# A change to a kernel

A Trainium2 kernel in Tile. Each change is traced through the code before it is run; then its result is given, and at the end why.

## The inputs

From the reference program:

~~~python
D_MODEL = 1024
BATCH = 1
SEQ = 2048
DEPTH = 1
HEAD_DIM = 64
ATT_HEADS = 8
ATT_KV_HEADS = 2
ATT_GROUP = ATT_HEADS // ATT_KV_HEADS
ATT_WIDTH = ATT_HEADS * HEAD_DIM
KV_WIDTH = ATT_KV_HEADS * HEAD_DIM
WINDOW = 128
BLOCK = 128
RWKV_HEADS = 8
RWKV_WIDTH = RWKV_HEADS * HEAD_DIM
DECAY_LORA = 64
AAA_LORA = 64
MV_LORA = 32
GATE_LORA = 128
MIX_WIDTH = ATT_WIDTH + RWKV_WIDTH
ATT_IN = ATT_WIDTH + 2 * KV_WIDTH
RWKV_IN_SIZES = (RWKV_WIDTH, RWKV_WIDTH, RWKV_WIDTH, DECAY_LORA, AAA_LORA, GATE_LORA)
SHIFT_WIDTH = sum(RWKV_IN_SIZES)
IN_WIDTH = ATT_IN + SHIFT_WIDTH
D_FF = 2816
CONV_WIDTH = 3
RMS_EPS = 1e-5
LNX_EPS = 64e-5
NEG_INF = -1e30
kernel_name = "hymba_swa_sink_alibi_rwkv7_convglu"
_first_inputs = setup_inputs
_narrow_inputs = setup_inputs
~~~

## The kernel

This version passes the check below. Parts that the changes do not touch are left out, as marked.

~~~python
import math
from contextlib import ExitStack
import concourse.bass as bass
import concourse.tile as tile
from concourse import mybir
from concourse.bass import ds
from concourse.masks import make_identity
from concourse._compat import with_exitstack
F32 = mybir.dt.float32
F32R = mybir.dt.float32r
AF = mybir.ActivationFunctionType
ALU = mybir.AluOpType
# ... lines 13 to 15 left out
P = 128
T = 2048
D = 1024
NK = D // P
BLK = 512
# ... lines 21 to 37 left out
def hybrid_trunk_kernel(
    ctx: ExitStack,
    tc: tile.TileContext,
    x, norm1_g, w_in, attn_sinks, shift_mu, w0, w2, a0, a2, g2, k_k, k_a, r_k,
    lnx_g, lnx_b, w_out, norm2_g, ffn_w_gate, ffn_w_up, conv_w, conv_b, ffn_w_down,
    final_g, out,
):
# ... lines 45 to 56 left out
    def tr_(**kw):
        in_order("pe", nc.tensor.transpose(**kw))
    def act(*args, **kw):
        in_order("act", nc.scalar.activation(*args, **kw))
# ... lines 61 to 79 left out
    gtt = gordered("tensor_tensor")
    gts = gordered("tensor_scalar")
    gcopy = gordered("tensor_copy")
    gmemset = gordered("memset")
    gsel = gordered("affine_select")
    giota = gordered("iota")
    tt = ordered("tensor_tensor")
    stt = ordered("scalar_tensor_tensor")
    tsc = ordered("tensor_scalar")
    vcopy = ordered("tensor_copy")
    recip = ordered("reciprocal")
    scan = ordered("tensor_tensor_scan")
    ttr = ordered("tensor_tensor_reduce")
    vred = ordered("tensor_reduce")
    vtrans = ordered("transpose")
    def f32(ap):
        return ap.bitcast(F32)
    cpool = ctx.enter_context(tc.tile_pool(name="consts", bufs=1))
    dpool = ctx.enter_context(tc.tile_pool(name="dram", bufs=1, space=DRAM))
    ddpool = ctx.enter_context(tc.tile_pool(name="dram2", bufs=3, space=DRAM))
    catT = dpool.tile([2 * RW, T], F32, name="catT")
    x2d = dpool.tile([T, D], F32, name="x2d")
    hTd = dpool.tile([P, NK, T], F32, name="hTd")
    ident = cpool.tile([P, P], F32, name="ident")
    make_identity(nc, ident)
    mhalf = cpool.tile([P, 8], F32, name="mhalf")
    nc.vector.memset(mhalf, -0.5)
    def dma(**kw):
        i = nc.sync.dma_start(**kw)
        if order.get("prologue", True):
            in_order("sp", i)
    xf = x[0]
    x_t = xf.rearrange("(n p) d -> n p d", p=P)
    cat3 = catT.rearrange("(k p) t -> p k t", p=P)
    w_in3 = w_in[0].rearrange("(k p) c -> p k c", p=P)
    out_t = out[0].rearrange("(n p) d -> n p d", p=P)
    x2_t = x2d.rearrange("(n p) d -> n p d", p=P)
    def rms_scale(pool, xt, sq, name):
        ms = pool.tile([P, 1], F32, tag="ms", name=f"ms_{name}", bufs=4)
        act(sq, xt, AF.Square, scale=1.0 / 32.0, accum_out=ms)
        rs = pool.tile([P, 1], F32, tag="rs", name=f"rs_{name}", bufs=4)
        gts(out=ms, in0=ms, scalar1=RMS_EPS, scalar2=None, op0=ALU.add)
        gtt(out=rs, in0=ms, in1=mhalf[:, 0:1], op=ALU.pow)
        return rs
    def mm3(ps, passes, first=True, last=True):
        n = len(passes)
        for i, (lh, ll, rh, rl) in enumerate(passes):
            mm(out=ps, lhsT=lh, rhs=rh, start=first and i == 0, stop=False)
            mm(out=ps, lhsT=lh, rhs=rl, start=False, stop=False)
            mm(out=ps, lhsT=ll, rhs=rh, start=False, stop=last and i == n - 1)
    with ExitStack() as A:
        acon = A.enter_context(tc.tile_pool(name="acon", bufs=1))
        hp = A.enter_context(tc.tile_pool(name="hp", bufs=1))
        wp = A.enter_context(tc.tile_pool(name="wp", bufs=2))
        sp = A.enter_context(tc.tile_pool(name="sp", bufs=2))
        tp = A.enter_context(tc.tile_pool(name="tp", bufs=1))
        pp = A.enter_context(tc.tile_pool(name="pp", bufs=2))
        ap_ = A.enter_context(tc.tile_pool(name="attn", bufs=1))
        ps_mm = A.enter_context(tc.tile_pool(name="ps_mm", bufs=2, space=PSUM))
        ps_pre = A.enter_context(tc.tile_pool(name="ps_pre", bufs=2, space=PSUM))
        ps_at = A.enter_context(tc.tile_pool(name="ps_at", bufs=2, space=PSUM))
        ps_ch = A.enter_context(tc.tile_pool(name="ps_ch", bufs=1, space=PSUM))
        xs0 = []
        for i in range(2):
            t_ = pp.tile([P, NCH, 2, P], F32, tag="W", name=f"x_{i}").rearrange("p c s t -> p (c s t)")
            xs0 += [t_[:, :D], t_[:, D:]]
        def tmp512(name, dt=F32, n=BLK):
            return tp.tile([P, n], dt, tag="t", name=name, bufs=3)
        def fin512(name):
            return tp.tile([P, BLK], F32, tag="f", name=name, bufs=2)
        def pre(name):
# ... lines 151 to 187 stand in the diff
        ones2 = acon.tile([P, 2], F32, name="ones2")
        onesb = acon.tile([P, P], F32, name="onesb")
        cent = acon.tile([P, P], F32, name="cent")
        rmask = acon.tile([P, NCH, C], mybir.dt.bfloat16, name="rmask")
        cmask = acon.tile([P, 2, C], F32, name="cmask")
        cmb = cmask.rearrange("p s t -> p (s t)").unsqueeze(1)
        qsc = acon.tile([P, 4], F32, name="qsc")
        bias = acon.tile([P, 256], F32, name="bias")
        kTh = acon.tile([P, 5, P], F32R, name="kTh")
        kTl = acon.tile([P, 5, P], F32R, name="kTl")
        vth = acon.tile([P, 5, P], F32R, name="vth")
        vtl = acon.tile([P, 5, P], F32R, name="vtl")
        NE = 3
        Es = [acon.tile([P, NCH, C + 1], F32, name=f"E{i}") for i in range(NE)]
# ... lines 202 to 211 stand in the diff
            ts_(out=w0h, in0=w0h, scalar1=0.5, scalar2=None, op0=ALU.mult)
            ts_(out=a0h, in0=a0h, scalar1=0.5, scalar2=None, op0=ALU.mult)
            ts_(out=nkk, in0=kk_, scalar1=-1.0, scalar2=None, op0=ALU.mult)
            ts_(out=hka, in0=ka_, scalar1=0.5, scalar2=None, op0=ALU.mult)
            ts_(out=oka, in0=ka_, scalar1=-0.5, scalar2=1.0, op0=ALU.mult, op1=ALU.add)
        def mixer_consts():
            nc.vector.memset(ones2, 0.0)
            nc.vector.memset(ones2[0:64, 0:1], 1.0)
            nc.vector.memset(ones2[64:128, 1:2], 1.0)
            nc.vector.memset(onesb, 0.0)
            nc.vector.memset(onesb[0:64, 0:64], 1.0)
            nc.vector.memset(onesb[64:128, 64:128], 1.0)
            stt(out=cent, in0=onesb, scalar=-1.0 / HD, in1=ident, op0=ALU.mult, op1=ALU.add)
            nc.vector.memset(rmask, 1.0)
            nc.vector.memset(rmask[:, :, 0:1], 0.0)
            nc.vector.memset(cmask, 1.0)
            for r in (0, 64):
                for s in (0, 1):
                    gsel(out=cmask[r:r + 64, s, :], in_=cmask[r:r + 64, s, :], pattern=[[1, C]],
                                            compare_op=ALU.is_gt if s == 0 else ALU.is_ge, fill=0.0, base=0,
                                            channel_multiplier=-1)
            for e in Es:
                nc.vector.memset(e[:, :, 0:1], 1.0)
            for t_ in TTs:
                gmemset(t_, 0.0)
            for s_ in state:
                nc.vector.memset(s_, 0.0)
            disti = tmp512("disti", mybir.dt.int32, 256)
            giota(disti, pattern=[[1, 256]], base=-128, channel_multiplier=-1)
            vcopy(out=bias, in_=disti)
            gsel(out=bias, in_=bias, pattern=[[-1, 256]], compare_op=ALU.is_ge,
                                    fill=NEG * 256.0, base=128, channel_multiplier=1)
            gsel(out=bias, in_=bias, pattern=[[1, 256]], compare_op=ALU.is_gt,
                                    fill=NEG * 256.0, base=0, channel_multiplier=-1)
            for j in range(4):
                nc.vector.memset(qsc[0:64, j:j + 1], 0.125 * 2.0 ** (j + 1))
                nc.vector.memset(qsc[64:128, j:j + 1], 0.125 * 2.0 ** (j + 5))
        def rcols(i):
            return [w_in3[:, :, ATT_IN + i * P:ATT_IN + (i + 1) * P]]
        tiles = [["wa", "k0", "r0", "gd", "v0"], ["k1", "r1", "v1", "ak", "av"], ["q0", "k2", "r2", "v2", "q1"],
                 ["k3", "r3", "v3", "q2", "q3"]]
        def wcols(nm):
            if nm in ("wa", "gd"):
                return rcols(12 if nm == "wa" else 13)
            if nm in ("ak", "av"):
                return [w_in3[:, :, 512:640] if nm == "ak" else w_in3[:, :, 640:768]]
            j = int(nm[1])
            if nm[0] == "q":
                return [w_in3[:, :, 64 * j:64 * j + 64], w_in3[:, :, 256 + 64 * j:320 + 64 * j]]
            return rcols({"r": 0, "k": 4, "v": 8}[nm[0]] + j)
        wseq = [(f"{nm}_{b}", wcols(nm)) for b in range(NBLK) for ph in tiles for nm in ph]
        wo_src = [w_out[0, 256 * m:256 * m + 256].rearrange("(k p) d -> p k d", p=P) for m in range(4)]
        wseq += [(f"wo{m}", wo_src[m]) for m in range(1, 4)]
        wseq += [(f"c{i}", [cat3[:, :, i * P:(i + 1) * P]]) for i in range(NOA)]
        wready = []
        wstage = []
        def w_dma():
            if not wseq:
                return
            name, srcs = wseq.pop(0)
            w32 = wp.tile([P, NK, P], F32, tag="w32", name=f"w32_{name}", bufs=2)
            o = 0
            if name[:2] == "wo":
                dma(out=w32.rearrange("p (k a) c -> p k (a c)", k=2), in_=srcs[:, :, 0:BLK])
                srcs = []
            for s in srcs:
                n = s.shape[-1]
                dma(out=w32[:, :, o:o + n], in_=s)
                o += n
            wstage.append((name, w32))
        def w_split(half):
            if wstage and wstage[0][0][:2] == "wo":
                return
            if half == 0:
# ... lines 286 to 288 left out
                wready.append((name, wp.tile([P, NK, P], F32R, tag="wh", name=f"wh_{name}"),
                               wp.tile([P, NK, P], F32R, tag="wl", name=f"wl_{name}")))
# ... lines 291 to 295 left out
            act(wh[:, ks], w32[:, ks], AF.Copy)
            gtt(out=wl[:, ks], in0=w32[:, ks], in1=f32(wh[:, ks]), op=ALU.subtract)
# ... lines 298 to 302 left out
        def defer(us, fn, key=None):
            clk["n"] += 1
            todo.append((clk["t"] + us, clk["n"], fn, key))
# ... lines 306 to 315 left out
        def t_in_proj(F, b, name, done):
            box = {}
            def piece(k):
                def go():
                    if k == 0:
                        nm, box["h"], box["l"] = wready.pop(0)
                        assert nm == f"{name}_{b}", (nm, name, b)
# ... lines 323 to 328 left out
                        box["ps"] = ps_mm.tile([P, BLK], F32, tag="mm", name=f"pin_{name}_{b}")
                    hh, hl = H[b]
                    for kk in (k, k + 1):
                        mm3(box["ps"], [(box["h"][:, kk], box["l"][:, kk], hh[kk], hl[kk])], first=kk == 0, last=kk == NK - 1)
                    if k == NK - 2:
                        done(box["ps"])
                return go
            for k in range(0, NK, 2):
                F.append((1.3, piece(k)))
        def wo_load():
            H["wo"] = sp.tile([P, D], F32, tag="x", name="wo_0", bufs=1)
            dma(out=H["wo"].rearrange("p (k c) -> p k c", k=2), in_=wo_src[0][:, :, 0:BLK])
        def wo_block():
            h_tiles(NBLK)
            def go(m):
# ... lines 344 to 348 left out
                for k in range(2):
                    hh, hl = (t_[2 * m + k] for t_ in H[NBLK])
                    act(hh, v[:, k], AF.Copy)
                    f = tt if k else gtt
                    f(out=hl, in0=v[:, k], in1=f32(hh), op=ALU.subtract)
# ... lines 354 to 360 left out
        def t_oproj(F, i):
            box = {}
            def piece(k):
                def go():
                    if k == 0:
                        need(f"h_{NBLK}")
                        nm, box["h"], box["l"] = wready.pop(0)
                        assert nm == f"c{i}"
                        w_split(0)
                        box["ps"] = ps_mm.tile([P, BLK], F32, tag="mm", name=f"poa_{i}")
                        box["x"] = tmp512(f"xr_{i}")
                        dma(out=box["x"], in_=x_t[i][:, 0:BLK])
# ... lines 373 to 375 left out
                    for kk in (k, k + 1):
                        mm3(box["ps"], [(box["h"][:, kk], box["l"][:, kk], wh_[kk], wl_[kk])], first=kk == 0, last=kk == NK - 1)
                    if k == NK - 2:
                        tt(out=box["x"], in0=box["ps"], in1=box["x"], op=ALU.add)
                        dma(out=x2_t[i][:, 0:BLK], in_=box["x"])
                return go
            for k in range(0, NK, 2):
                F.append((1.3, piece(k)))
        def shift_into(b, i, dst, name, then=None):
            def done(ps):
                tmp = tmp512(f"sh_{name}_{b}")
                act(tmp, ps, AF.Copy, scale=omu[:, i:i + 1])
                act(carry[:, b % 2, i:i + 1], ps[:, BLK - 1:BLK], AF.Copy)
# ... lines 389 to 396 left out
        def ht_load(i):
            if i < 4:
                xt = xs0[i]
            else:
                xt = sp.tile([P, D], F32, tag="x", name=f"x_{i}", bufs=1)
                dma(out=xt, in_=x_t[i])
            junk = tmp512(f"sq_{i}", mybir.dt.bfloat16, D)
# ... lines 404 to 406 left out
        def ht_tr(i, q):
            ps = pre(f"pth_{i}_{q}").rearrange("p (k t) -> p k t", k=4)
            for k in range(4):
                tr_(out=ps[:, k], in_=H["x", i][:, (4 * q + k) * P:(4 * q + k + 1) * P], identity=ident)
            is_ = slice(i * P, (i + 1) * P)
            ht = tmp512(f"ht_{i}_{q}").rearrange("p (k t) -> p k t", k=4)
            for k in range(4):
                act(ht[:, k], ps[:, k], AF.Copy, scale=n1g[:, 4 * q + k:4 * q + k + 1])
            dma(out=hTd[:, 4 * q:4 * q + 4, is_], in_=ht)
        def h_tiles(b):
            H[b] = ([hp.tile([P, BLK], F32R, tag=f"hh{k}", name=f"hh_{b}_{k}") for k in range(NK)],
                    [hp.tile([P, BLK], F32R, tag=f"hl{k}", name=f"hl_{b}_{k}") for k in range(NK)])
        def ht0(q, kk):
            pool, tag = ((ps_pre, "pre"), (ps_at, "at"))[kk % 2]
            ps = pool.tile([P, BLK], F32, tag=tag, name=f"pth_{q}_{kk}")[:, :2 * P]
            ts_ = slice(2 * q * P, 2 * q * P + 2 * P)
            for i in range(2):
                tr_(out=ps[:, i * P:(i + 1) * P], in_=xs0[2 * q + i][:, kk * P:(kk + 1) * P], identity=ident)
            hh, hl = (t_[kk][:, ts_] for t_ in H[0])
            act(hh, ps, AF.Copy, scale=n1g[:, kk:kk + 1])
            stt(out=hl, in0=ps, scalar=n1g[:, kk:kk + 1], in1=f32(hh), op0=ALU.mult, op1=ALU.subtract)
        def h_split(b):
            hh, hl = H[b]
            for k in range(NK):
                def go(k=k):
                    act(hh[k], f32(hl[k]), AF.Copy)
                    if k % 3 == 2:
                        gtt(out=hl[k], in0=f32(hl[k]), in1=f32(hh[k]), op=ALU.subtract)
                    else:
                        defer(0.6, lambda: tt(out=hl[k], in0=f32(hl[k]), in1=f32(hh[k]), op=ALU.subtract), f"h_{b}")
                defer(1.5 + 0.6 * k, go, f"h_{b}")
        def h_block(b):
            h_tiles(b)
            for k in range(NK):
                dma(out=f32(H[b][1][k]), in_=hTd[:, k, b * BLK:(b + 1) * BLK])
            h_split(b)
        def t_block(F, b):
            def wa2(ua):
# ... lines 445 to 447 left out
                act(xh, ua, AF.Copy)
                gtt(out=xl, in0=ua, in1=f32(xh), op=ALU.subtract)
                H[b, "wa"] = (xh, xl)
            def gd2(ug):
                act(ug, ug, AF.Tanh, scale=0.5)
                gts(out=ug, in0=ug, scalar1=0.5, scalar2=0.5, op0=ALU.mult, op1=ALU.add)
                def go():
                    gh = wp.tile([P, BLK], F32R, tag="gh", name=f"gh_{b}")
                    gl = wp.tile([P, BLK], F32R, tag="gl", name=f"gl_{b}")
                    act(gh, ug, AF.Copy)
                    gtt(out=gl, in0=ug, in1=f32(gh), op=ALU.subtract)
                    H[b, "gd"] = (gh, gl)
                defer(1.2, go, f"gd_{b}")
            def wa_done(ps):
                u = tmp512(f"wa_{b}")
                shift_into(b, 12, u, "wa", lambda: wa2(u))(ps)
            def gd_done(ps):
                u = tmp512(f"gd_{b}")
                shift_into(b, 13, u, "gd", lambda: gd2(u))(ps)
            return {"wa": wa_done, "gd": gd_done}
        def t_kv(F, b):
            def ak_done(ps):
# ... lines 470 to 475 left out
                act(kh, ps, AF.Copy)
                defer(0.8, lambda: tt(out=kl, in0=ps, in1=f32(kh), op=ALU.subtract), f"kv_{b}")
            def av_done(ps):
                vc = tmp512(f"vc_{b}")
                act(vc, ps, AF.Copy)
                H[b, "vc"] = vc
            def vtr():
# ... lines 483 to 486 left out
                pt = pre(f"pvt_{b}").rearrange("p (n t) -> p n t", n=4)
                for n in range(4):
                    tr_(out=pt[:, n], in_=H[b, "vc"][:, n * P:(n + 1) * P], identity=ident)
                act(vth[:, 1:], pt, AF.Copy)
                defer(0.8, lambda: tt(out=vtl[:, 1:], in0=pt, in1=f32(vth[:, 1:]), op=ALU.subtract), f"kv_{b}")
# ... lines 492 to 494 left out
        def t_prep(F, n):
# ... lines 496 to 501 left out
            def k_done(ps):
                kT = S["k"] = pp.tile([P, BLK], F32, tag="k", name=f"k_{u}", bufs=1)
                def sq():
                    kk2 = S["kk2"] = tp.tile([P, BLK], F32, tag="n2b", name=f"kk2_{u}")
                    act(kk2, kT, AF.Square, scale=kk_[:, jc])
                shift_into(b, 4 + j, kT, f"k{j}", sq)(ps)
            def pss():
                need(f"k{j}_{b}")
                need(f"k{j}_{b}")
                ps = pre(f"pss_{u}")
                mm(out=ps[0:2, :], lhsT=ones2, rhs=S["kk2"], start=True, stop=True)
                ssb = tmp512(f"ssb_{u}")[0:2]
                act(ssb, ps[0:2, :], AF.Copy)
                nd = ddpool.tile([2, BLK], F32, tag="nd", name=f"nd_{u}")
                dma(out=nd, in_=ssb)
                S["nq"] = tp.tile([P, 8], F32, tag="nq", name=f"nq_{u}")
                dma(out=S["nq"], in_=nd.rearrange("h (q t) -> (h q) t", t=8))
# ... lines 519 to 524 left out
            def norm():
# ... lines 526 to 529 left out
                dma(out=nd2.rearrange("h (q t) -> (h q) t", t=8), in_=nq)
                n2b = S["n2b"] = tp.tile([P, BLK], F32, tag="n2b", name=f"n2b_{u}")
                for hh in range(2):
                    dma(out=n2b[hs[hh]], in_=nd2[hh:hh + 1, :].broadcast_to([64, BLK]))
            def pw_():
# ... lines 535 to 537 left out
                pw = pre(f"pw_{u}")
                mm3(pw, [(lwh[0:64, js], lwl[0:64, js], xh[0:64], xl[0:64])])
                sw = S["En"] = tp.tile([P, BLK], F32, tag="En", name=f"sw_{u}")
# ... lines 541 to 549 left out
            def lora():
                xh, xl = H[b, "wa"]
                pa = pre(f"pa_{u}")
                mm3(pa, [(lwh[64:128, js], lwl[64:128, js], xh[64:128], xl[64:128])])
                BK = tp.tile([P, NCH, 2, C], F32, tag="BK", name=f"BK_{u}")
# ... lines 555 to 558 left out
                am = S["kp"] = tp.tile([P, BLK], F32, tag="am", name=f"am_{u}")
                gts(out=v3(am), in0=at, scalar1=hka[:, jc], scalar2=oka[:, jc], op0=ALU.mult, op1=ALU.add)
                gts(out=at, in0=at, scalar1=0.5, scalar2=0.5, op0=ALU.mult, op1=ALU.add)
            def ew1():
                need(f"k{j}_{b}")
                gtt(out=S["kp"], in0=S["kp"], in1=S["k"], op=ALU.mult)
            def ew2():
                stt(out=S["at"], in0=v3(S["k"]), scalar=kk_[:, jc], in1=S["at"], op0=ALU.mult, op1=ALU.mult)
            def ew3():
# ... lines 568 to 570 left out
                gtt(out=BK[:, :, 1], in0=v3(S["kp"]), in1=v3(S["En"]), op=ALU.mult)
            def ew4():
                gtt(out=S["BK4"][:, :, 0], in0=S["at"], in1=v3(S["En"]), op=ALU.mult)
# ... lines 574 to 580 left out
            S["pss"], S["pw"], S["lora"], S["norm"], S["ew"] = pss, pw_, lora, norm, (ew1, ew2, ew3, ew4, ew5, ew6)
            S["done"] = dict(k=k_done, r=r_done, v=v_done)
        def t_x(F, n):
# ... lines 584 to 594 left out
                        S["SV"] = pp.tile([P, NCH, 2, C], F32, tag="SV", name=f"SV_{u}")
# ... lines 596 to 605 left out
            def pbk(hh):
                def go():
                    BKt, BK = S["BKt"], S["BK"]
                    s, o = hs[hh], hs[1 - hh]
                    pt = v3(pre(f"pbk_{u}_{hh}"))
                    for c in range(NCH):
                        tr_(out=pt[:, c], in_=BK[s, c, :], identity=ident[s, s])
                    if hh == 0:
                        act(BKt[:, :, hh], pt, AF.Copy)
                    else:
                        act(BKt[s, :, hh], pt[o], AF.Copy)
                        act(BKt[o, :, hh], pt[s], AF.Copy)
                return go
            def pb():
                ps = pre(f"pb_{u}")
                mm(out=ps, lhsT=onesb, rhs=S["rk"], start=True, stop=True)
                bv = S["bv"] = tp.tile([P, BLK], F32, tag="bv", name=f"bv_{u}", bufs=2)
                tt(out=bv, in0=ps, in1=S["v"], op=ALU.mult)
            def px(q, hh):
                def go():
# ... lines 626 to 628 left out
                    ps = pre(f"px_{u}_{q}_{hh}").rearrange("p (c t) -> p c t", c=4)
                    for c in range(4):
                        mm(out=ps[:, c], lhsT=S["BK"][s, 4 * q + c, :], rhs=W[s, 4 * q + c, hh, :], start=True, stop=True)
                    tt(out=XB[s, cs, :], in0=ps[0:64], in1=cmb[0:64].broadcast_to([64, 4, P]), op=ALU.mult)
                    act(W[o, cs, hh, :], ps[64:128], AF.Copy)
# ... lines 634 to 636 left out
            def inv_in():
                XB = S["XB"]
                dL = ddpool.tile([2, NCH, 2, 32, 32], F32, tag="dL", name=f"dL_{u}")
                for hh in range(2):
                    for d in range(2):
                        r0 = 64 * hh + 32 * d
                        dma(out=dL[hh, :, d].rearrange("c i t -> i c t"),
                                          in_=XB[r0:r0 + 32, :, 32 * d:32 * d + 32])
                S["LL"] = tp.tile([P, 32, 32], F32, tag="LL", name=f"LL_{u}")
                M = S["M"] = tp.tile([P, 8, 32], F32, tag="M", name=f"M_{u}")
# ... lines 647 to 651 left out
                dma(out=S["LL"], in_=dLf.unsqueeze(0).broadcast_to([4, 32, 32, 32]))
            def pv():
                SV = S["SV"]
                ps = pre(f"pv_{u}").rearrange("p (q h v) -> p q h v", q=4, h=2)
# ... lines 656 to 659 left out
                for e in range(2):
                    for hh in range(2):
                        act(SV4[hs[1 - hh], :, e, hh, :], ps[hs[e], :, hh, :], AF.Copy)
            def subst():
                M, LL = S["M"], S["LL"]
                for i in range(31):
# ... lines 666 to 668 left out
                    def mul(i=i, m=m, w=w, box=box):
                        Mt = tp.tile([P, 96], F32, tag="Mt", name=f"Mt_{u}_{i}")
                        box["m"] = Mt[:, :m * w].rearrange("p (k t) -> p k t", k=m)
                        tt(out=box["m"], in0=M[:, :m, i:i + 1].broadcast_to([P, m, w]),
                           in1=LL[:, i:i + 1, i + 1:].broadcast_to([P, m, w]), op=ALU.mult)
# ... lines 674 to 681 left out
            def inv_out():
                M = S["M"]
                dT = ddpool.tile([2, NCH, 2, 32, 32], F32, tag="dT", name=f"dT_{u}")
                dma(out=dT.rearrange("h c d (k g) t -> g (h c d) k t", g=4), in_=M)
                TT = S["TT"] = TTs[n % 2]
                for hh in range(2):
                    for d in range(2):
                        r0 = 64 * hh + 32 * d
                        dma(out=TT[r0:r0 + 32, :, 32 * d:32 * d + 32],
                                          in_=dT[hh, :, d].rearrange("c i t -> i c t"))
            def merge0():
                S["T11"] = tp.tile([P, NCH, 32], F32, tag="T11", name=f"T11_{u}")
                vtrans(out=S["T11"], in_=S["TT"][:, :, 0:32])
            def merge1():
                TT, XB, T11 = S["TT"], S["XB"], S["T11"]
                ph = pre(f"ph_{u}")[:, 0:256].rearrange("p (c t) -> p c t", c=NCH)
                Hs = S["Hs"] = fin512(f"Hs_{u}")[:, 0:256].rearrange("p (c t) -> p c t", c=NCH)
# ... lines 699 to 702 left out
                for hh in range(2):
                    up = slice(64 * hh + 32, 64 * hh + 64)
                    act(Hs[up], ph[up], AF.Copy)
            def merge2():
                TT, Hs = S["TT"], S["Hs"]
                ph = pre(f"ph2_{u}")[:, 0:256].rearrange("p (c t) -> p c t", c=NCH)
# ... lines 709 to 712 left out
                for hh in range(2):
                    lo = slice(64 * hh, 64 * hh + 32)
                    act(TT[lo, :, 32:64], ph[lo], AF.Copy)
            return dict(writes=writes, pbk=pbk, pb=pb, px=px, inv_in=inv_in, pv=pv, subst=subst, subst_to=subst_to, inv_out=inv_out,
                        merge0=merge0, merge1=merge1, merge2=merge2)
        def chain(n, fill):
# ... lines 719 to 724 left out
            for c in range(NCH):
                pc = ps_ch.tile([P, 3, C], F32, tag="ch", name=f"pc_{u}_{c}")
                Se = tp.tile([P, C], F32, tag="Se", name=f"Se_{u}_{c}", bufs=2)
                Pt = tp.tile([P, C], F32, tag="Pt", name=f"Pt_{u}_{c}", bufs=2)
                eC = E[:, c, C:C + 1]
                for hh, s in enumerate(hs):
                    mm(out=pc[s, 0], lhsT=W[:, c, hh, 0:C], rhs=SV[:, c, hh, :], start=True, stop=True)
                act(Pt, pc[:, 0], AF.Copy)
                def y1(c=c, pY=pY):
                    for hh, s in enumerate(hs):
# ... lines 735 to 737 left out
                for hh, s in enumerate(hs):
                    act(Se[s], SV[s, c, hh, :], AF.Copy, scale=eC[s])
# ... lines 740 to 744 left out
                for hh, s in enumerate(hs):
                    mm(out=pc[s, 1], lhsT=TT[s, c, :], rhs=Pt[s], start=True, stop=True)
                vcopy(out=SV[hs[0], c, 0, :], in_=pc[hs[0], 1])
                act(SV[hs[1], c, 1, :], pc[hs[1], 1], AF.Copy)
                fill()
                for hh, s in enumerate(hs):
                    mm(out=pc[s, 2], lhsT=BKt[:, c, hh, :], rhs=SV[:, c, hh, :], start=True, stop=True)
                if c < NCH - 1:
                    for hh, s in enumerate(hs):
# ... lines 754 to 756 left out
                for hh, s in enumerate(hs):
                    mm(out=pY[s, c], lhsT=XB[s, c, C:2 * C], rhs=SV[s, c, hh, :], start=False, stop=True)
                fill()
            Y = S["Y"] = tp.tile([P, NCH, C], F32, tag="Y", name=f"Y_{u}")
            ysq = fin512(f"ysq_{u}")
            def go0():
                act(Y, pY, AF.Copy)
                act(ysq, pY.rearrange("p c v -> p (c v)"), AF.Square, scale=0.125)
                defer(2.5, go1, f"y_{u}")
            var = tp.tile([P, 8], F32, tag="var", name=f"var_{u}")
            def go1():
                vred(out=var, in_=v3(ysq), axis=AX.X, op=ALU.add)
                gts(out=var, in0=var, scalar1=LNX_EPS, scalar2=None, op0=ALU.add)
                gtt(out=var, in0=var, in1=mhalf, op=ALU.pow)
                defer(1.5, go2, f"y_{u}")
            def go2():
                gtt(out=Y, in0=Y, in1=var.unsqueeze(2).broadcast_to([P, NCH, C]), op=ALU.mult)
            defer(0.1, go0, "ycopy")
        def t_out(n):
# ... lines 776 to 780 left out
            def py(hh):
                def go():
                    if hh == 0:
# ... lines 784 to 786 left out
                        S["yl"] = fin512(f"yl_{u}")
                    yl, s = S["yl"], hs[hh]
                    ps = pre(f"py_{u}_{hh}")
                    for c in range(NCH):
                        tr_(out=ps[0:64, c * C:(c + 1) * C], in_=S["Y"][s, c], identity=ident[s, s])
                    act(yl[s], ps[0:64], AF.Identity, scale=lxg[s, jc], bias=lxb[s, jc])
                    if hh == 1:
                        gtt(out=yl, in0=yl, in1=S["bv"], op=ALU.add)
                return go
            def pg():
# ... lines 797 to 799 left out
                ps = pre(f"pg_{u}")
                mm3(ps, [(lgh[:, js], lgl[:, js], gh, gl)])
                yo = fin512(f"yo_{u}")
                tt(out=yo, in0=ps, in1=S["yl"], op=ALU.mult)
                dma(out=catT[RW + j * P:RW + (j + 1) * P, b * BLK:(b + 1) * BLK], in_=yo)
            return py, pg
        def q_done(b, j):
            def done(ps):
                qh = ap_.tile([P, BLK], F32R, tag="qh", name=f"qh{j}_{b}", bufs=2)
                ql = ap_.tile([P, BLK], F32R, tag="ql", name=f"ql{j}_{b}", bufs=2)
                act(qh, ps, AF.Copy, scale=qsc[:, j:j + 1])
                defer(0.8, lambda: stt(out=ql, in0=ps, scalar=qsc[:, j:j + 1], in1=f32(qh), op0=ALU.mult, op1=ALU.subtract),
# ... lines 812 to 814 left out
        def t_attn(n):
# ... lines 816 to 819 left out
            def scores(q2, g):
                def go():
# ... lines 822 to 830 left out
                    Pm = S[q2, g] = ap_.tile([P, 2, 256], F32, tag="P", name=f"P_{u}", bufs=2)
                    m = ap_.tile([P, 2], F32, tag="m", name=f"m_{u}", bufs=2)
                    nm = ap_.tile([P, 2], F32, tag="nm", name=f"nm_{u}", bufs=2)
                    es = ap_.tile([P, 2], F32, tag="es", name=f"es_{u}", bufs=2)
                    sm = ap_.tile([P, 2], F32, tag="sm", name=f"sm_{u}", bufs=2)
                    pS = ps_at.tile([P, 2, 256], F32, tag="at", name=f"pS_{u}")
                    for e in range(2):
                        qb = 2 * q2 + e
                        w0 = w0_(q2, e)
                        kks = slice(qb + w0 // P, qb + 2)
                        qs = slice(qb * P, (qb + 1) * P)
                        mm3(pS[:, e, w0:], [(qh[gs, qs], ql[gs, qs], kTh[gs, kks].rearrange("p n t -> p (n t)"),
                                             kTl[gs, kks].rearrange("p n t -> p (n t)"))])
                    for e in range(2):
                        w0 = w0_(q2, e)
                        ttr(out=Pm[:, e, w0:], in0=pS[:, e, w0:], in1=bias[:, w0:],
                                                       scale=2.0 ** -(hd + 1), scalar=sinkb[:, hd:hd + 1], op0=ALU.add,
                                                       op1=ALU.max, accum_out=m[:, e:e + 1])
                    tsc(out=nm, in0=m, scalar1=-1.0, scalar2=None, op0=ALU.mult)
                    tt(out=es, in0=nm, in1=sinkb[:, hd:hd + 1].broadcast_to([P, 2]), op=ALU.add)
                    def go1():
                        act(es, es, AF.Exp)
                        for e in range(2):
                            w0 = w0_(q2, e)
                            act(Pm[:, e, w0:], Pm[:, e, w0:], AF.Exp, bias=nm[:, e:e + 1], accum_out=sm[:, e:e + 1])
                        defer(1.2, go2, f"p_{u}")
                    def go2():
                        tt(out=sm, in0=sm, in1=es, op=ALU.add)
                        recip(out=sm, in_=sm)
                        for e in range(2):
                            w0 = w0_(q2, e)
                            tsc(out=Pm[:, e, w0:], in0=Pm[:, e, w0:], scalar1=sm[:, e:e + 1], scalar2=None, op0=ALU.mult)
                    defer(1.5, go1, f"p_{u}")
                return go
            def ptr(q2, g):
                def go():
                    u = f"{b}_{j}_{q2}_{g}"
                    e0 = 1 if (b == 0 and q2 == 0) else 0
                    need(f"p_{u}")
                    need(f"p_{u}")
                    Pm = S[q2, g]
                    pT = ps_at.tile([P, 4, P], F32, tag="at", name=f"pT_{u}")
                    for i in range(e0, 4):
                        tr_(out=pT[:, i], in_=Pm[:, i // 2, (i % 2) * P:(i % 2 + 1) * P], identity=ident)
                    th = S["th", g] = ap_.tile([P, 4, P], F32R, tag="pth", name=f"pth_{u}")
                    tl = S["tl", g] = ap_.tile([P, 4, P], F32R, tag="ptl", name=f"ptl_{u}")
                    act(th[:, e0:], pT[:, e0:], AF.Copy)
                    defer(0.6, lambda: tt(out=tl[:, e0:], in0=pT[:, e0:], in1=f32(th[:, e0:]), op=ALU.subtract), f"t_{u}")
                return go
            def pv(q2, g):
                def go():
                    u = f"{b}_{j}_{q2}_{g}"
                    e0 = 1 if (b == 0 and q2 == 0) else 0
                    assert H["vb"] == b
                    need(f"t_{u}")
                    th, tl = S["th", g], S["tl", g]
                    gs = hs[g]
                    pO = ps_at.tile([P, 2, P], F32, tag="at", name=f"pO_{u}")
                    for e in range(2):
                        qb = 2 * q2 + e
                        mm3(pO[0:64, e], [(vth[:, qb + kb, gs], vtl[:, qb + kb, gs], th[:, 2 * e + kb], tl[:, 2 * e + kb])
                                          for kb in range(e0 if e == 0 else 0, 2)])
                    act(S["o"][gs, q2 * 256:(q2 + 1) * 256], pO[0:64].rearrange("p e q -> p (e q)"), AF.Copy)
                    if q2 == 1:
                        r0 = 64 * (4 * g + j)
                        dma(out=catT[r0:r0 + 64, b * BLK:(b + 1) * BLK], in_=S["o"][gs])
                return go
            return scores, ptr, pv
        NU = NBLK * NPAIR
        MS = 0.0
        MINQ = 1.0
        SB0, SB1 = 6.5, 17.0
        TS = 21.5
        ATS = [((7, 9, 17, 18), (11, 14, 19, 21), (13, 16, 20.5, 23)),
               ((4, 6, 13.5, 15.5), (9, 12, 18, 21), (11, 14, 20, 23)),
               ((4, 6, 13.5, 15.5), (9, 12, 18, 21), (11, 14, 20, 23)),
# ... lines 907 to 915 stand in the diff
            order["prologue"] = n < -1
            blk = PR and pn % NPAIR == 0
            dense, other = [], []
            def at(pos, cost, fn):
                other.append((pos, cost, fn))
            def slot(i, cost, fn):
                at((i + 0.3) / 24, cost, fn)
            if 0 <= xn < NU:
                X = U[xn]["X"] = t_x(None, xn)
                X["writes"](0)()
                X["writes"](2)()
                slot(0, 0.0, X["writes"](1))
                slot(0.5, 0.0, X["writes"](3))
                for i, (q, hh) in enumerate(((0, 0), (1, 0), (0, 1), (1, 1))):
                    slot(0.5 * i if blk or pn == NU else i, 0.86, X["px"](q, hh))
                slot(1.6 if blk else 3.1, 0.0, X["inv_in"])
                slot(1.7 if blk else 4, 0.43, X["pbk"](0))
                slot(2 if blk else 6, 0.43, X["pbk"](1))
                slot(13, 0.86, X["pb"])
                slot(3 if blk else 8, 0.86, X["pv"])
                slot(SB0, 0.0, X["subst"])
                for i in range(1, 31):
                    slot(SB0 + (SB1 - SB0) * i / 30, 0.0, X["subst_to"](i))
                slot(SB1 + 0.1, 0.0, X["inv_out"])
                slot(TS, 0.0, X["merge0"])
                slot(22, 0.4, X["merge1"])
                slot(23, 0.4, X["merge2"])
            if 0 <= on < NU:
                py, pg = t_out(on)
                slot(9, 0.43, py(0))
                slot(10, 0.43, py(1))
                slot(12, 0.65, pg)
            if 0 <= an < NU:
                sc, pt, pv = t_attn(an)
                ss = ATS[an % NPAIR]
                for f, c, sl in zip((sc, pt, pv), (0.65, 0.43, 0.65), ss):
                    for i in range(4):
                        slot(sl[i], c, f(i // 2, i % 2))
            head = []
            if vtr_next is not None:
                slot(1, 0.43, vtr_next)
                vtr_next = None
            if PR:
                b, j = divmod(pn, NPAIR)
                if pn == NU - 1:
                    slot(20, 0.0, wo_load)
                if b + 1 < NBLK:
                    i = 4 * (b + 1) + j
                    slot(14 if n == -2 else 4, 0.0, lambda i=i: ht_load(i))
                    slot(20 if n == -2 else 14, 0.43, lambda i=i: ht_tr(i, 0))
                    slot(22 if n == -2 else 16, 0.43, lambda i=i: ht_tr(i, 1))
                if blk:
                    if b == 0:
                        head.append((0.0, lambda: h_tiles(0)))
                        head.append((0.0, lambda: [ht_load(i) for i in range(4)]))
                        for q in range(2):
                            for k in range(NK):
                                if q and k == 4:
                                    head.append((0.0, lambda: [w_split(0), w_split(1)]))
                                head.append((0.43, lambda q=q, k=k: ht0(q, k)))
                    else:
                        slot(-1.5, 0.0, lambda: h_block(b))
                done = {}
                if j == 0:
                    done = t_block(None, b)
                elif j == 1:
                    done, vtr_next = t_kv(None, b)
                t_prep(None, pn)
                S = U[pn]
                for nm in tiles[j]:
                    if nm[0] == "q":
                        fn = q_done(b, int(nm[1]))
                    else:
                        fn = done.get(nm) or S["done"][nm[0]]
                    t_in_proj(dense, b, nm, fn)
                    if nm[0] == "k":
                        dense.append((0.65, S["pw"]))
                    elif nm[0] == "r":
# ... lines 994 to 1000 stand in the diff
                    dense.insert(min(vi + o, len(dense)), (0.0, fn))
            if not PR and n < NU + 1:
                if pn == NU:
                    slot(-1.5, 0.0, wo_block)
                for i in {NU: range(5), NU + 1: range(5, 11), NU + 2: range(11, NOA)}[pn]:
                    t_oproj(dense, i)
            dense = head + dense
            other.sort(key=lambda t: t[0])
            total = sum(c for c, _ in dense) + sum(c for _, c, _ in other)
            hops = 3 * NCH
            dstart = 2.4 / 24 if (blk and n >= 0) or pn == NU else -1.0
            st = dict(done=0.0, hop=0, turn=1)
            def run_until(lim):
                while True:
                    o = bool(other) and other[0][0] <= lim
                    d = bool(dense) and (st["done"] + 0.5 * dense[0][0] <= total * lim or lim >= 1.0) and lim >= dstart
                    if o and (not d or st["turn"] == 0):
                        _, c, fn = other.pop(0)
                        st["turn"] = 1 if c > 0 else 0
                    elif d:
                        c, fn = dense.pop(0)
                        st["turn"] = 0
                    else:
                        break
                    tick(c)
                    fn()
                    st["done"] += c
            def fill():
                st["hop"] += 1
                was = st["done"]
                tick(0.25)
                run_until(MS + (1 - MS) * st["hop"] / hops)
                while dense and st["done"] - was < MINQ:
                    c, fn = dense.pop(0)
                    tick(c)
                    fn()
                    st["done"] += c
            if n == NU:
                tick(1e9)
            if 0 <= n < NU:
                chain(n, fill)
            for i in range(20):
                run_until(i / 19)
            run_until(2.0)
    order["on"] = False
    with ExitStack() as B:
        h2 = B.enter_context(tc.tile_pool(name="h2", bufs=1))
        sp = B.enter_context(tc.tile_pool(name="fsp", bufs=2))
        wp = B.enter_context(tc.tile_pool(name="fwp", bufs=2))
        ps_gu = B.enter_context(tc.tile_pool(name="ps_gu", bufs=4, space=PSUM))
        ps_dn = B.enter_context(tc.tile_pool(name="ps_dn", bufs=4, space=PSUM))
        O = ExitStack()
        op_ = O.enter_context(tc.tile_pool(name="op", bufs=1))
        n2g = h2.tile([P, NK], F32, name="n2g")
        nc.gpsimd.dma_start(out=n2g, in_=norm2_g[0].rearrange("(j p) -> p j", p=P))
        wg3 = ffn_w_gate[0].rearrange("(k p) f -> p k f", p=P)
        wu3 = ffn_w_up[0].rearrange("(k p) f -> p k f", p=P)
        def split_w(src, tag, name, bufs, pool=wp):
            s = wp.tile([P, D], F32, tag="st", name=f"s_{name}", bufs=3)
            sv = s.rearrange("p (k f) -> p k f", k=NK) if len(src.shape) == 3 else s
            nc.sync.dma_start(out=sv, in_=src)
            a = pool.tile([P, D], F32R, tag=tag + "h", name=f"h_{name}", bufs=bufs)
            l = pool.tile([P, D], F32R, tag=tag + "l", name=f"l_{name}", bufs=bufs)
            act(a, s, AF.Copy)
            nc.gpsimd.tensor_tensor(out=l, in0=s, in1=f32(a), op=ALU.subtract)
            return a, l
        def wo_half(e):
            wo = []
            for k in range(NK):
                if k % 2 == 0:
# ... lines 1071 to 1074 left out
                act(a, s[:, k % 2], AF.Copy)
                tt(out=l, in0=s[:, k % 2], in1=f32(a), op=ALU.subtract)
                wo.append((a, l))
            return wo
        def o_job(wo, i, e, dst=None):
# ... lines 1080 to 1082 left out
            mm3(ps, [(chh[:, k * P:(k + 1) * P], cll[:, k * P:(k + 1) * P], *wo[k]) for k in range(NK)])
# ... lines 1084 to 1088 left out
        def half_tiles(hf):
            hh = [h2.tile([P, HALF], F32R, tag=f"h2h{k}", name=f"h2h_{hf}_{k}") for k in range(NK)]
            hl = [h2.tile([P, HALF], F32R, tag=f"h2l{k}", name=f"h2l_{hf}_{k}") for k in range(NK)]
            acc = [sp.tile([P, D], F32, tag="acc", name=f"acc_{hf}_{n}", bufs=8) for n in range(8)]
            return hh, hl, acc
        def half_prep(hf, hh, hl, acc, q):
            xs = []
            for n in range(4):
# ... lines 1097 to 1103 left out
                xs.append(xn)
            for k in range(NK):
                ps = ps_gu.tile([P, 512], F32, tag="gu", name=f"pt2_{hf}_{q}_{k}")
                for n in range(4):
                    nc.tensor.transpose(out=ps[:, n * P:(n + 1) * P], in_=xs[n][:, k * P:(k + 1) * P], identity=ident)
                qs = slice(q * 512, q * 512 + 512)
                act(hh[k][:, qs], ps, AF.Copy, scale=n2g[:, k:k + 1])
                stt(out=hl[k][:, qs], in0=ps, scalar=n2g[:, k:k + 1], in1=f32(hh[k][:, qs]), op0=ALU.mult, op1=ALU.subtract)
# ... lines 1112 to 1134 left out
        nc.gpsimd.dma_start(out=fgb, in_=final_g.rearrange("(o d) -> o d", o=1).broadcast_to([P, D]))
# ... lines 1136 to 1138 left out
        for hf in range(NHALF):
# ... lines 1140 to 1144 left out
            def gate_up(f):
# ... lines 1146 to 1150 left out
                for q in range(2):
                    qs = slice(q * 512, q * 512 + 512)
                    pg = ps_gu.tile([P, 512], F32, tag="gu", name=f"pg_{hf}_{f}_{q}")
                    mm3(pg, [(gh[:, k * P:(k + 1) * P], gl[:, k * P:(k + 1) * P], hh[k][:, qs], hl[k][:, qs]) for k in range(NK)])
                    pu = ps_gu.tile([P, 512], F32, tag="gu", name=f"pu_{hf}_{f}_{q}")
                    mm3(pu, [(uh[:, k * P:(k + 1) * P], ul[:, k * P:(k + 1) * P], hh[k][:, qs], hl[k][:, qs]) for k in range(NK)])
# ... lines 1157 to 1162 left out
                    if hf < NHALF - 1 or q == 0:
                        act(halo[:, f, :], pg[:, 510:512], AF.Copy)
                    act(cc, cc, AF.Silu)
                    tt(out=cc, in0=pu, in1=cc, op=ALU.mult)
                    act(ah[:, qs], cc, AF.Copy)
                    nc.gpsimd.tensor_tensor(out=al[:, qs], in0=cc, in1=f32(ah[:, qs]), op=ALU.subtract)
                return ah, al
            def down(fts, acts):
                ws = [split_w(ffn_w_down[0, f * P:(f + 1) * P, :], "wd", f"d_{hf}_{f}", GRP + 1, fp) for f in fts]
                for n in range(8):
                    ns = slice(n * P, (n + 1) * P)
                    for e in range(2):
                        es = slice(512 * e, 512 * e + 512)
                        ps = ps_dn.tile([P, 512], F32, tag="dn", name=f"pd_{hf}_{fts[0]}_{n}_{e}")
                        mm3(ps, [(a[0][:, ns], a[1][:, ns], w[0][:, es], w[1][:, es]) for a, w in zip(acts, ws)])
                        tt(out=acc[n][:, es], in0=ps, in1=acc[n][:, es], op=ALU.add)
            pend = None
            for f0 in range(0, NF, GRP):
                fts = list(range(f0, min(NF, f0 + GRP)))
# ... lines 1182 to 1191 left out
_INS = ['x', 'norm1_g', 'w_in', 'attn_sinks', 'shift_mu', 'w0', 'w2', 'a0', 'a2', 'g2', 'k_k', 'k_a', 'r_k',
        'lnx_g', 'lnx_b', 'w_out', 'norm2_g', 'ffn_w_gate', 'ffn_w_up', 'conv_w', 'conv_b', 'ffn_w_down', 'final_g']
_OUTS = [((1, 2048, 1024), 'float32')]
def kernel(**inputs):
# ... lines 1196 to 1202 left out
    for name in _INS:
        a = _np.ascontiguousarray(inputs[name])
        arrays[f"in_{name}_dram"] = a
        args.append(nc.dram_tensor(f"in_{name}_dram", a.shape, _mybir.dt.from_np(a.dtype), kind="ExternalInput").ap())
    for i, (shape, dtype) in enumerate(_OUTS):
        dt = _mybir.dt.from_np(_np.dtype(dtype))
        args.append(nc.dram_tensor(f"out_{i}_dram", shape, dt, kind="ExternalOutput").ap())
# ... lines 1210 to 1214 left out
~~~

## The check

Each version is built for the chip and then run in the instruction-level simulator with its race detector on. The run must end, and the outputs must be finite and agree with the reference within bounds. A version can fail by a data race, a semaphore race, a deadlock, NaN or inf, wrong values, a read of memory that it has not written, or a refusal by the build. The simulator fills memory that was never written with NaN and refuses most reads of bytes that still belong to an earlier tile. Tile gives a tile its slot at its first write; tiles of one tag take their slots in the order in which the code first writes them, while other ready work may be reordered; a deadlock over slots is found when the kernel is built.

## Change 1, to the kernel above

~~~diff
--- before.py
+++ after.py
@@ -151,37 +151,51 @@
             return ps_pre.tile([P, BLK], F32, tag="pre", name=name)
         dma(out=xs0[0], in_=x_t[0])
         chans = dict(n1g=norm1_g, mu=shift_mu, w0h=w0, a0h=a0, kk=k_k, ka=k_a, rk=r_k, lxg=lnx_g, lxb=lnx_b)
-        ncol = sum(a.shape[1] for a in chans.values()) // P
-        crow = tmp512("crow")[:ncol, :P]
-        cst = acon.tile([P, ncol], F32, name="cst")
-        cv, o = {}, 0
-        for nm, a in chans.items():
-            m = a.shape[1] // P
-            nc.scalar.dma_start(out=crow[o:o + m], in_=a[0].rearrange("(j p) -> j p", p=P))
-            cv[nm] = cst[:, o:o + m]
-            o += m
+        csize = {nm: a.shape[1] // P for nm, a in chans.items()}
+        csts = [acon.tile([P, n], F32, name=f"cst{i}") for i, n in enumerate((NK, sum(csize.values()) - NK))]
+        cgroups = (["n1g"], list(chans)[1:])
+        cv, crows = {}, []
+        for g, cst in zip(cgroups, csts):
+            o = 0
+            for nm in g:
+                cv[nm] = cst[:, o:o + csize[nm]]
+                o += csize[nm]
+        def channel_rows(i):
+            crow = tp.tile([P, BLK], F32, tag="bv", name=f"crow{i}", bufs=2)[:csts[i].shape[1], :P]
+            o = 0
+            for nm in cgroups[i]:
+                dma(out=crow[o:o + csize[nm]], in_=chans[nm][0].rearrange("(j p) -> j p", p=P))
+                o += csize[nm]
+            crows.append(crow)
+        def channel_consts(i):
+            n = csts[i].shape[1]
+            ps = pre(f"pcst{i}")[:, :n]
+            tr_(out=ps, in_=crows[i], identity=ident[:n, :n])
+            vcopy(out=csts[i], in_=ps)
         n1g, mu, w0h, a0h, kk_, ka_, rk_, lxg, lxb = cv.values()
+        channel_rows(0)
         for i in range(1, 4):
             dma(out=xs0[i], in_=x_t[i])
         lwh = acon.tile([P, RW], F32R, name="lwh")
         lwl = acon.tile([P, RW], F32R, name="lwl")
         lgh = acon.tile([P, RW], F32R, name="lgh")
         lgl = acon.tile([P, RW], F32R, name="lgl")
+        lora = []
+        def lora_load():
+            for nm, srcs in (("lw", (w2, a2)), ("lg", (g2,))):
+                t = fin512(f"{nm}32")
+                n = P // len(srcs)
+                for i, src in enumerate(srcs):
+                    dma(out=t[i * n:(i + 1) * n], in_=src[0])
+                lora.append(t)
         def lora_weights():
-            lw32 = tmp512("lw32")
-            nc.scalar.dma_start(out=lw32[0:64], in_=w2[0])
-            nc.scalar.dma_start(out=lw32[64:128], in_=a2[0])
-            act(lwh, lw32, AF.Copy)
-            gtt(out=lwl, in0=lw32, in1=f32(lwh), op=ALU.subtract)
-            lg32 = tmp512("lg32")
-            nc.scalar.dma_start(out=lg32, in_=g2[0])
-            act(lgh, lg32, AF.Copy)
-            gtt(out=lgl, in0=lg32, in1=f32(lgh), op=ALU.subtract)
+            for t, h, l in zip(lora, (lwh, lgh), (lwl, lgl)):
+                act(h, t, AF.Copy)
+                gtt(out=l, in0=t, in1=f32(h), op=ALU.subtract)
         omu = acon.tile([P, 14], F32, name="omu")
         carry = acon.tile([P, 2, 14], F32, name="carry")
         nc.vector.memset(carry, 0.0)
         sinkb = acon.tile([P, 8], F32, name="sinkb")
-        nc.scalar.dma_start(out=sinkb, in_=attn_sinks[0:1, :].broadcast_to([P, 8]))
         nkk = acon.tile([P, 4], F32, name="nkk")
         hka = acon.tile([P, 4], F32, name="hka")
         oka = acon.tile([P, 4], F32, name="oka")
@@ -202,10 +216,6 @@
         TTs = [acon.tile([P, NCH, C], F32, name=f"TT{i}") for i in range(2)]
         state = [acon.tile([P, C], F32, name=f"state{j}") for j in range(NPAIR)]
         hs = [slice(0, 64), slice(64, 128)]
-        def channel_consts():
-            ps = pre("pcst")[:, :ncol]
-            tr_(out=ps, in_=crow, identity=ident[:ncol, :ncol])
-            vcopy(out=cst, in_=ps)
         def channel_scales():
             ts_ = tsc
             ts_(out=omu, in0=mu, scalar1=-1.0, scalar2=1.0, op0=ALU.mult, op1=ALU.add)
@@ -907,9 +917,12 @@
                ((4, 6, 12, 14), (9, 11.5, 16.5, 19), (11, 13.5, 18.5, 21))]
         vtr_next = None
         w_dma()
+        channel_rows(1)
         w_dma()
+        lora_load()
+        dma(out=sinkb, in_=attn_sinks[0:1, :].broadcast_to([P, 8]))
         mixer_consts()
-        channel_consts()
+        channel_consts(0)
         for n in range(-2, NU + 1):
             pn, xn, an, on = n + 2, n + 1, n, n - 1
             PR = pn < NU
@@ -994,7 +1007,7 @@
                         dense.append((0.9, S["pss"]))
                         dense.append((0.65, S["lora"]))
                 if n == -2:
-                    dense.insert(1, (0.0, lambda: [channel_scales(), lora_weights()]))
+                    dense.insert(1, (0.0, lambda: [channel_consts(1), channel_scales(), lora_weights()]))
                 ews = S["ew"]
                 vi = [i for i, d in enumerate(dense) if d[1] is S["lora"]][0] + 1
                 for fn, o in ((ews[5], 8), (ews[4], 6), (ews[3], 5), (ews[2], 4), (S["norm"], 3), (ews[1], 2), (ews[0], 1)):
~~~

### Trace

1. Hunks in order.
 - Hunk 1a: one `cst` becomes `csts[0]` and `csts[1]` in `acon`. `crow` moves from tag "t" to two tiles of tag "bv" (`bufs=2`) in `tp`, and its loads move from `nc.scalar` to `dma` (SP). `channel_consts(i)` takes a `pre` PSUM tile.
 - Hunk 1b: `lw32` and `lg32` move from tag "t" to tag "f" (`fin512`, 2 slots). Loads go into `lora_load`, splits stay in `lora_weights`.
 - Hunk 1c: the `sinkb` load leaves the scalar queue.
 - Hunk 2: the old `channel_consts` is removed.
 - Hunk 3: the prologue becomes `w_dma`, `channel_rows(1)`, `w_dma`, `lora_load`, the `sinkb` load, `mixer_consts`, `channel_consts(0)`.
 - Hunk 4: `channel_consts(1)` joins the lambda inserted at `dense` index 1 when n is -2.

2. Do the sizes match? `norm1_g` gives 1024/128 = 8 columns, equal to `NK`. `shift_mu` has 3*512 + 64 + 64 + 128 = 1792 entries, so 14 columns, matching `omu` at `[P, 14]`. The other seven have 512 entries each, so 4 columns each and 28 in all. `csts[1]` has 14 + 28 = 42 columns. In `channel_rows(1)`, `o` runs 0, 14, 18, 22, 26, 30, 34, 38 and ends at 42, which fits `crow[:42, :P]`. `channel_rows(0)` fills rows 0 to 7 of an 8-row view. Every row that is later transposed is written.

3. Do the names still point at the right columns? `cgroups` is `["n1g"]` followed by `list(chans)[1:]`, so `cv` is filled as n1g, mu, w0h, a0h, kk, ka, rk, lxg, lxb. That is the order of the unpacking from `cv.values()`. In the second group `o` restarts at 0, in step with the restart inside `channel_rows(1)`. mu is columns 0 to 13 in both, and lxb is 38 to 41. The mapping holds.

4. Is the transpose legal? For i = 1, `in_=crows[1]` is [42, 128], `identity=ident[:42, :42]` and `out=ps` is [128, 42] fp32, 168 bytes in one bank. For i = 0 it is [8, 128] with an 8x8 identity into [128, 8]. The operands are all F32 and start at partition 0. `crows` is indexed by call order: `channel_rows(0)` is called right after the unpacking and `channel_rows(1)` after the first `w_dma()`, so `crows[0]` and `crows[1]` are what their indices say. The vector copy reads PSUM and writes SBUF, which the Trainium skill's PSUM page permits.

5. Who reads `csts[0]` first? `n1g` scales the activation and the `stt` in `ht0`, and the activation in `ht_tr`. Both are emitted inside the n loop. `channel_consts(0)` is emitted before that loop, so the write precedes them in program order and Tile records the dependency.

6. Can anything read `csts[1]` before `channel_consts(1)`? This is the sharpest question, since this write has moved past the whole head. At n = -2, pn = 0 and j = 0, and xn, an and on are all negative, so `t_x`, `t_attn` and `t_out` emit nothing. The head holds `h_tiles`, `ht_load`, `ht0` and `w_split`. The printed parts of these use `n1g` only.
 - `dense.insert(1, ...)` acts before `dense = head + dense`, so the lambda follows the head and the first `wa` piece.
 - That piece (k = 0) runs matmuls of kk = 0 and 1. `done` runs only at `k == NK - 2`, that is k = 6, and `omu` is first read there.
 - The `other` entries at n = -2 are `ht_load(4)` and `ht_tr(4, ...)`, which read `n1g` through the printed lines.
 Lines 323 to 328 and 404 to 406 are left out, so a read hidden there cannot be examined.
 Inside the lambda, `channel_consts(1)` comes before `channel_scales()`, whose `tsc` calls read `mu`, `w0h`, `a0h`, `kk_` and `ka_`. `w0h` and `a0h` are scaled in place after the copy, so the copy does not overwrite scaled values.

7. Does tag "bv" keep the rows intact? `crow0` and `crow1` take its two slots at their first DMAs. The next tile of the tag is `bv_{u}` in `pb`, first emitted at xn = 0, which is n = -1. By then both transposes have been emitted, in `channel_consts(0)` before the loop and `channel_consts(1)` at n = -2. The third tile waits on the release of `crow0`, whose only reader is the first transpose. The fourth waits on `crow1`. There is no cycle.

8. Does tag "f" deadlock? `lw32` and `lg32` take both slots in `lora_load`. Their last readers are the `act` and `gtt` of `lora_weights`, emitted at n = -2. The first later user is `Hs_{u}` in `merge1` at n = -1. The prologue and n = -2 emit no other `fin512` tile in the printed lines, since `yl`, `ysq` and `yo` all belong to n >= 0. The releases do not depend on those later tiles.

9. Can the forced order of SP loads close a cycle? The order is xs0[0], crow0, xs0[1..3], one `w32`, crow1, the second `w32`, lw (two), lg, sinkb. Every destination is on its first use of a slot, and `w32` has `bufs=2` for exactly the two tiles. No load in this list waits for compute. A later load may wait on `w_split`, whose input is a `w32` already earlier in the list. The Trainium skill's DMA page says loads through one queue do not complete in order. Readers therefore need completion semaphores; Tile makes these from tile accesses, so the transpose waits for all eight row loads rather than for the last one.

10. Are the LoRA loads whole? For "lw", n = 128/2 = 64: w2 goes to rows 0 to 63 and a2 to 64 to 127, each 512 wide. For "lg", n = 128. `lora` is [lw, lg] when `lora_weights` zips it with `(lwh, lgh)` and `(lwl, lgl)`. The inner `def lora()` sits in `t_prep`'s own scope, so it does not rebind the list. Matmuls read `lwh` in `pw_` and `lora`, queued after index 1 of `dense`, hence after the splits. All loads are fp32 to fp32, so no cast reaches an HWDGE queue.

11. Does the `pre` ring of two hold? `pcst0` is copied out before `ht0` starts. `pcst1` follows sixteen `ht0` calls that alternate "pre" and "at"; each "pre" tile is read by an `act` and an `stt` emitted in the same call. `pcst1` waits only on those earlier reads, and its own reader is emitted immediately. The open `wa` accumulation is in `ps_mm`, another pool and bank, so the fresh start of this transpose cannot clear its written bits.

12. Does `sinkb` land before use? Its reader is in `scores`, at an >= 0. The load is emitted in the prologue, with the same shape as before.

13. Space: tags "bv" and "f" already hold [P, 512] fp32 tiles with two slots, so they do not grow. The constants keep 50 columns (32 + 168 bytes against 200).

14. Weighing: no fault appears. The riskiest new access is the first read of `csts[1]`, now written after the head. It closes with `dense.insert(1, (0.0, lambda: [channel_consts(1), channel_scales(), lora_weights()]))` against the `k == NK - 2` guard on `done`. What remains is the omitted lines. The forecast is a pass.

Verdict before the run: it passes the check (chance of passing: 91 in 100).

### Result

The version passed the check.

## Why change 1 passed

A near version deadlocked:

~~~text
DeadlockException: Deadlock detected!
Tile M_0_1_1235 (needed by I-1236, InstMemset from kernel.py::76) is waiting for a slot of tag 'M' of pool 'tp' (bufs=1); all of that tag's slots are held by M_0_0_701.
Tile SV_0_2_1968 (needed by I-1969, InstTensorCopy from kernel.py::76) is waiting for a slot of tag 'SV' of pool 'pp' (bufs=2); all of that tag's slots are held by SV_0_0_635, SV_0_1_1125.
Tile disti_188 (needed by I-189, InstIota from kernel.py::76) is waiting for a slot of tag 't' of pool 'tp' (bufs=3); all of that tag's slots are held by crow1_148, lg32_162, lw32_159.
[cut]
~~~

From that version to this one:

~~~diff
--- before.py
+++ after.py
@@ -162,5 +162,5 @@
                 o += csize[nm]
         def channel_rows(i):
-            crow = tmp512(f"crow{i}")[:csts[i].shape[1], :P]
+            crow = tp.tile([P, BLK], F32, tag="bv", name=f"crow{i}", bufs=2)[:csts[i].shape[1], :P]
             o = 0
             for nm in cgroups[i]:
@@ -184,5 +184,5 @@
         def lora_load():
             for nm, srcs in (("lw", (w2, a2)), ("lg", (g2,))):
-                t = tmp512(f"{nm}32")
+                t = fin512(f"{nm}32")
                 n = P // len(srcs)
                 for i, src in enumerate(srcs):
~~~

The riskiest place is the tag "t" ring (3 slots). `mixer_consts` emits `giota(disti, ...)` on a `tmp512` tile before the loop, while `channel_consts(1)` and `lora_weights` are emitted only at n = -2.

In the near version crow1, lw32 and lg32 also used `tmp512`, and the message lists exactly these three as holders when disti asks for a slot. Their last readers come later in program order. The LoRA `gtt` calls follow `giota` through the g-ordered Pool wrappers. The crow1 transpose likely sits behind `ht0`, whose activations need `csts[0]`, copied by `vcopy` after `vcopy(out=bias, in_=disti)`. The ordering helpers are partly left out. Nothing could free a slot. The M and SV waits in the message are likely downstream.

Here `tag="bv"` and `fin512` keep those tiles off "t". The next "bv" tile is in `pb` and the next "f" tile in `merge1`, both at n = -1, after the readers at n = -2, so disti finds a free slot. In the kernel before the change, only `crow` held "t" when disti asked; lw32 and lg32 were first written at n = -2. The rule, that a slot is freed only after its tile's accesses, is shown by the message and the stated slot behaviour.

On a chip. No chip run of this version is shown, and a pass in the simulator leaves that open.

The trace in hindsight. Steps 7 and 8 decided it: they show that `crow1`'s slot of "bv" and both slots of "f" are held from the prologue to n = -2, that `crow0` is read already before the loop, and that both tags are next wanted at n = -1. The trace never names `disti`, the tile that starved in the near version, though step 1 records the move off tag "t". Step 6 rested partly on left-out lines and said so; step 2's 512-entry rows rest on shapes not printed. The pass settles, for the simulator, the doubts about early reads of `csts[1]` and about a cycle among the SP loads.

To carry over. When loads are hoisted above setup code but their last readers stay later, list every tile of the same tag first written in between, and check that the ring has a slot left for each.
